# A change to a kernel

A Trainium2 kernel in raw Bass. Each change is traced through the code before it is run; then its result is given, and at the end why.

## The inputs

From the reference program:

~~~python
D_MODEL = 2048
BATCH = 1
SEQ = 256
DEPTH = 1
DEC_BATCH = 8
DEC_SEQ = 1
PAST_LEN = 2048
PAGE_SIZE = 128
POOL_WINDOWS = (2, 4, 8, 16)
POOL_GROUPS = 4
POOL_DIM = D_MODEL
POOL_GC = POOL_DIM // POOL_GROUPS
POOL_BUF = 15
D_INNER = 2 * D_MODEL
SSD_HEAD_DIM = 64
SSD_HEADS = D_INNER // SSD_HEAD_DIM
SSD_GROUPS = 8
SSD_HPG = SSD_HEADS // SSD_GROUPS
D_STATE = 128
CONV_WIDTH = 4
CONV_DIM = D_INNER + 2 * SSD_GROUPS * D_STATE
SSD_CHUNK = 128
N_MEM = 256
MEM_HEADS = 4
MEM_HEAD_DIM = 128
MEM_DIM = MEM_HEADS * MEM_HEAD_DIM
D_FF = -(-8 * D_MODEL // (3 * 256)) * 256
IN_DIM = POOL_DIM + D_INNER + CONV_DIM + SSD_HEADS + 2 * D_MODEL
SPLIT_1 = POOL_DIM
SPLIT_2 = SPLIT_1 + D_INNER
SPLIT_3 = SPLIT_2 + CONV_DIM
SPLIT_4 = SPLIT_3 + SSD_HEADS
SPLIT_5 = SPLIT_4 + D_MODEL
ALPHA = (2 * DEPTH) ** 0.25
BETA = (8 * DEPTH) ** -0.25
LN_EPS = 1e-5
RMS_EPS = 1e-5
kernel_name = 'hybrid_pool_ssd_memory_decoder_step'
~~~

The reference program's inputs, by name, type and shape:

~~~text
x_prompt: float32 [1, 256, 2048]
x_sample: float32 [8, 1, 2048]
mem_prompt: float32 [1, 256, 2048]
state_ssd: float32 [1, 8, 64, 64, 128]
state_conv: float32 [1, 8, 3, 6144]
state_pool: float32 [1, 8, 15, 2048]
cache_mem_k: float32 [1, 8, 256, 4, 128]
cache_mem_v: float32 [1, 8, 256, 4, 128]
w_in: float32 [1, 2048, 16448]
w_pool: float32 [1, 4, 512, 512]
pool_scale: float32 [1, 2048]
w_pool_br: float32 [1, 2048, 2048]
conv_w: float32 [1, 4, 6144]
conv_b: float32 [1, 6144]
dt_bias: float32 [1, 64]
a_log: float32 [1, 64]
d_skip: float32 [1, 64]
ssd_norm_w: float32 [1, 4096]
w_ssd_br: float32 [1, 4096, 2048]
w_out: float32 [1, 2048, 2048]
ln_mix_g: float32 [1, 2048]
ln_mix_b: float32 [1, 2048]
w_mq: float32 [1, 2048, 512]
w_mk: float32 [1, 2048, 512]
w_mv: float32 [1, 2048, 512]
w_mo: float32 [1, 512, 2048]
ln_mem_g: float32 [1, 2048]
ln_mem_b: float32 [1, 2048]
w_ffn_gate: float32 [1, 2048, 5632]
w_ffn_up: float32 [1, 2048, 5632]
w_ffn_down: float32 [1, 5632, 2048]
ln_ffn_g: float32 [1, 2048]
ln_ffn_b: float32 [1, 2048]
~~~

## The kernel

This version passes the check below. Parts that the changes do not touch are left out, as marked.

~~~python
from contextlib import ExitStack, contextmanager
import math
import numpy as np
import concourse.bass as bass
from concourse import mybir
F32 = mybir.dt.float32
F32R = mybir.dt.float32r
ALU = mybir.AluOpType
ACT = mybir.ActivationFunctionType
AX_X = mybir.AxisListType.X
P = 128
D_MODEL = 2048
SEQ = 256
NSAMP = 8
T = SEQ + NSAMP
KT = D_MODEL // P
WINDOWS = (2, 4, 8, 16)
POOL_HIST = 15
GROUPS = 8
# ... lines 20 to 24 left out
CONV_DIM = D_INNER + 2 * GROUPS * D_STATE
CT = CONV_DIM // P
CPG = CT // GROUPS
XPG = 4
YT = D_INNER // P
N_MEM = 256
MH = 4
MHD = 128
MEM_DIM = MH * MHD
D_FF = -(-8 * D_MODEL // (3 * 256)) * 256
FT = D_FF // P
ALPHA = 2 ** 0.25
LN_EPS = 1e-5
RMS_EPS = 1e-5
RING = 4
UNIT = 1024
# ... lines 41 to 57 left out
U_Q = 2 * 4
U_MO = 8
# ... lines 60 to 67 stand in the diff
SPLIT_IN_SSD = 14
N_UNITS = GROUPS * (U_BCX + U_Z) + U_UP + U_POOL + U_BRA + U_BRB + U_OUT + U_MEM + U_Q + U_MO + U_F1 + U_F2
class Tally:
    def __init__(self):
        self.base, self.k, self.per, self.reg = 0, 0, 0, None
    def add(self, n=1):
        self.k += n
        return self.now()
    def now(self, less=0):
        v = self.base + self.k - less
        return v if self.reg is None else self.reg * self.per + v
# ... lines 79 to 83 left out
def rounds(eng, n, tallies, per):
    with eng.Fori(0, n) as i:
        frozen = {}
        for name, p in per.items():
            t = tallies[name]
            t.base, t.k, t.per, t.reg = t.base + t.k, 0, p, i
        for name, t in tallies.items():
            if name not in per:
                frozen[name] = t.k
        yield i
        for name, p in per.items():
            assert tallies[name].k == p, (name, tallies[name].k, p)
        for name, t in tallies.items():
            assert name in per or t.k == frozen.get(name, 0), (name, t.k)
    for name, p in per.items():
        t = tallies[name]
        t.base, t.k, t.reg = t.base + n * p, 0, None
# ... lines 101 to 108 left out
def plan_pooling():
# ... lines 110 to 115 left out
    events, block, unit, item = [], 0, 0, 0
    for kind, i in order:
        e = Event(kind, i, block, unit, item)
        block, unit, item = block + len(e.blocks), e.end, item + e.tiles
        events.append(e)
    read = {}
# ... lines 122 to 129 left out
def flat(ap):
    return ap.rearrange("p a b -> p (a b)")
def build(nc, a, o):
    ctx = ExitStack()
    with ctx:
        def sem(name):
            return ctx.enter_context(nc.semaphore(name))
        def alloc(stack, name, shape, dt=F32):
            return stack.enter_context(nc.sbuf_tensor("sb_" + name, shape, dt))
        def overlay(skip, **tensors):
            out = []
            with ExitStack() as s:
                if skip:
                    alloc(s, f"skip_{next(iter(tensors))}", [P, skip // 4])
                for name, (shape, *dt) in tensors.items():
                    out.append(alloc(s, name, shape, *dt))
            return out
# ... lines 147 to 157 stand in the diff
        eps = alloc(ctx, "eps", [P, 3])
        pivot = alloc(ctx, "pivot", [P, T], F32R)
        dtxc = alloc(ctx, "dtxc", [P, GROUPS * NSAMP, XPG])
        decc = alloc(ctx, "decc", [P, GROUPS * NSAMP, XPG])
        def vcol(name, i, n=1):
            if isinstance(i, int):
                return vec[:, VEC_AT[name] + i:VEC_AT[name] + i + n]
            return vec[:, bass.ds(i + VEC_AT[name], n)]
        GP = [ctx.enter_context(nc.psum_tensor(f"G{k}", [P, 2, 512], F32)) for k in range(2)]
        MP = [ctx.enter_context(nc.psum_tensor(f"M{k}", [P, 2, 512], F32)) for k in range(2)]
        G = [[GP[k][:, j, :] for j in range(2)] for k in range(2)]
        M = [MP[j // 2][:, j % 2, :] for j in range(4)]
        SETS = [G[0], G[1], [M[2], M[3]], [M[0], M[1]]]
        PAIRS = [GP[0], GP[1], MP[1], MP[0]]
        def attended(h):
            return (M[2], M[3], G[0][0], M[0])[h][:, 0:SEQ]
        YB = 2 * YT * T * 4
        yH, yL = overlay(0, yH=([P, YT, T], F32R), yL=([P, YT, T], F32R))
        (zs, cumbc, xdt, BT, CTt, cbm, cmask, E, MM, Btok, bcs, R, cacc, dttok, ncum, wtok, dts, chist) = overlay(
            YB, zs=([P, XPG, T],), cumbc=([P, HPG, SEQ],), xdt=([P, 2, HPG * 64],),
            BT=([P, T],), CTt=([P, T],), cbm=([P, 384],), cmask=([P, 384],), E=([P, 2, 384],),
            MM=([P, 3, 384],), Btok=([P, 2, P],), bcs=([NSAMP, 2 * P],),
            R=([P, 2, CONV_W - 1 + T],), cacc=([P, 2, T],), dttok=([P, 2, HEADS],), ncum=([P, 2, HEADS],),
# ... lines 181 to 190 stand in the diff
        dtx_bc = cumbc[:, 0, :].rearrange("p (s i) -> p s i", i=XPG)
        xs = resid[:, 0:XPG, :]
        yg = resid[:, XPG:2 * XPG, :]
        wdt, hist, hpool, S, dAtok, pcol, pxs, ctmp = overlay(
# ... lines 195 to 212 left out
        sums, squares, KTm, Vn, mean, lrstd, memH, memL, memraw, PT, ssT, sP, sPT, smx, snm, srs, sri = overlay(
# ... lines 214 to 216 left out
            sP=([32, N_MEM],), sPT=([P, 2, 32],), smx=([P, 9],), snm=([P, 9],), srs=([P, 9],), sri=([P, 9],))
        kc, qT = overlay(YB, kc=([P, MH, NSAMP, N_MEM],), qT=([P, MH, T],))
        (vc,) = overlay(YB, vc=([P, MH, NSAMP, 2, MHD],))
        oH, oL = overlay(0, oH=([P, MH, T], F32R), oL=([P, MH, T], F32R))
        AT_MEM = (2 * 4 * T + 2 * MH * N_MEM + 2 * T) * 4
        (Pe,) = overlay(AT_MEM + 2 * KT * N_MEM * 4, Pe=([P, 2 * MH, N_MEM],))
        sums3, squares3, mean2, lrstd2, hH, hL, hf, sgF, outer, bcb = overlay(
# ... lines 224 to 229 stand in the diff
        MEAN, RSTD = [mean, mean2, mean2], [lrstd, lrstd2, lrstd2]
        STAT = [G[1], [M[0], M[1]], [M[0], M[1]]]
# ... lines 232 to 235 left out
        landed = [sem(f"landed{k}") for k in range(RING)]
        hi_ready, lo_ready, used = sem("hi_ready"), sem("lo_ready"), sem("used")
        in_x, in_misc = [sem(f"in_x{c}") for c in range(4)], sem("in_misc")
        act_step, dve_step = sem("act_step"), sem("dve_step")
        s = {n: sem(n) for n in (
            "fst_free bcp_ready ss_in0 ss_in1 ss_in2 ss_in3 sc_in0 sc_in1 sc_in2 sc_in3 ss_used bc_ps sy_base ssq_ready ssq_ps ssd_ready sy_ready syh_ready syl_ready b_in0 b_in1 pool_past seg_ready w_sum y2_ready kv_out tails_out x_hi x_lo dt_psum dt_z dt_exp dt_u dt_ln dt_ready dA_tok_ps dA_tok cum_ps cum_sb cumt_ps "
            "pre_exp pre_done scr_out dts_in ones_set "
            "raw_ready conv_done xbc_ready xtok_ps btok_ps btok_sb bc_rows cb_ps xdt_ready e_ready m_ready "
# ... lines 244 to 250 stand in the diff
        block = ctx.enter_context(nc.Block())
        @block.sync
# ... lines 253 to 268 left out
        def _(pe):
            t = Tallies()
            pe.sem_inc(used, RING)
# ... lines 272 to 278 left out
            def unit(plan):
                u = t["unit"]
                assert u.base % RING == 0 and (u.reg is None or u.per % RING == 0)
                slot = u.k % RING
                pe.wait_ge(lo_ready, u.add() + RING)
                for p in plan:
                    last = mm3(slot, *p)
                last.then_inc(used, 1)
            def block_units(H, L, kts, out, n=T, between=None, before=None):
                for q in range(0, kts, 4):
                    if before:
                        before(q // 4)
                    unit([(kk * BLK + j * P, H[:, q + kk, 0:n], L[:, q + kk, 0:n], out[j][:, 0:n],
                           q + kk == 0, q + kk == kts - 1) for kk in range(4) for j in range(2)])
                    if between:
                        between(q // 4)
            def bc_units(out, before=None):
                for j in range(2):
# ... lines 297 to 303 stand in the diff
                for k in range(KT):
                    last = pe.matmul(M[0][0:HEADS, 0:T], wdt[:, k, :], resid[:, k, :], start=k == 0, stop=k == KT - 1)
                last.then_inc(s["dt_psum"], 1)
            def decays(part):
# ... lines 308 to 314 left out
                elif part == 1:
                    pe.wait_ge(s["dA_tok"], 2)
                    pe.wait_ge(s["ones_set"], 1)
# ... lines 318 to 437 left out
            with rounds(pe, 7, t, dict(unit=12, sgm=2, br_read=2)):
                branch(yH, yL, YT)
            def pivot_sum(n):
# ... lines 441 to 450 stand in the diff
                    if b >= 2:
                        pe.wait_ge(s["res_ready"], 8 * n + b - 1)
                    out = SETS[first + b % 2]
                    def before(q):
# ... lines 455 to 458 left out
                        if b and q == kts // 4 - 1:
                            less_pivot(n, out)
# ... lines 461 to 474 stand in the diff
                pe.wait_ge(s["res_ready"], 8 * n + 8)
                add(STAT[n][0], resid[:, KT - 2:KT, :], 1).then_inc(s["ln_sum"], 1)
                pe.wait_ge(s["dsq_ready"], 8 * n + 8)
                add(STAT[n][1], SQUARES[n][:, 1], 1).then_inc(s["ln_sq"], 1)
            project(0, mixH, mixL, KT, 2, lambda q: pe.wait_ge(s["mix_lo"], 2 * KT + 4 * (q + 1)))
# ... lines 480 to 488 stand in the diff
                pe.wait_ge(s[f"kc_in{h // 2}"], 16)
                for m in range(2):
# ... lines 491 to 532 left out
            def values(b, out, between=None):
                for q in range(4):
                    slot = t["unit"].k % RING
                    pe.wait_ge(lo_ready, t["unit"].add() + RING)
# ... lines 537 to 544 left out
                            last = pe.matmul(o_, mL, wH, start=False, stop=k == KT - 1)
                    last.then_inc(used, 1)
                    between(q)
# ... lines 548 to 554 stand in the diff
                for h in range(MH):
                    for b in range(2):
                        last = pe.matmul(M[h][:, b * N_MEM:b * N_MEM + N_MEM], qT[:, h, b * P:b * P + P], KTm[:, h, :],
# ... lines 558 to 584 left out
            for b in range(8):
                if b >= 3:
                    pe.wait_ge(s["res_ready"], 8 + b - 2)
# ... lines 588 to 590 left out
                unit([(kk * BLK + j * P, oH[:, kk, :], oL[:, kk, :], out[j][:, 0:T],
                       kk == 0, b == 0 and kk == 3) for kk in range(4) for j in range(2)])
                if b == 2:
                    for k in (1, 2):
# ... lines 595 to 608 stand in the diff
        @block.scalar
        def _(act):
            t = Tallies()
            def step(ins):
                ins.then_inc(act_step, 1)
                act.wait_ge(act_step, t["step"].add())
            def split(n):
                u = t["unit"]
                assert u.base % RING == 0 and (u.reg is None or u.per % RING == 0)
                for _ in range(n):
                    slot = u.k % RING
                    lap = u.base // RING + u.k // RING + 1
                    if u.reg is not None:
                        lap = u.reg * (u.per // RING) + lap
                    act.wait_ge(landed[slot], lap * 16)
                    act.wait_ge(used, u.add())
                    act.activation(whi[:, slot, :], raw[:, slot, :], ACT.Copy).then_inc(hi_ready, 1)
            def finished(units):
# ... lines 627 to 633 stand in the diff
            split(3)
            def raws(outs):
                for j in range(2):
                    n = t["raw"]
                    if n.reg is not None or n.k >= 2:
                        act.wait_ge(s["conv_done"], n.now(1))
# ... lines 640 to 642 left out
            def silus(dests):
                for j in range(2):
                    c = t["conv"]
                    act.wait_ge(s["conv_done"], c.add())
                    act.activation(dests[j], cacc[:, (c.k - 1) % 2, :], ACT.Silu).then_inc(s["xbc_ready"], 1)
            def z_block(j):
                finished(4)
                for k in range(2):
                    act.activation(zs[:, 2 * j + k, :], SETS[j][k][:, 0:T], ACT.Silu).then_inc(s["z_ready"], 1)
            def heads(h0):
                for h in (h0, h0 + 1):
                    act.wait_ge(s["seg_ready"], START["seg_ready"] + t["e"].add())
# ... lines 655 to 783 left out
            def merge():
# ... lines 785 to 787 left out
                for j in range(2):
                    act.wait_ge(s["br_read"], START["br_read"] + t["br"].now(1 - j))
# ... lines 790 to 797 left out
            act.activation(sqs, CS[:, :, :], ACT.Square).then_inc(s["ssq_ready"], 1)
            gate(norm=sample_norm)
            merge()
            with rounds(act, 7, t, dict(unit=12, done=12, br=2, mf=2)):
                gate()
# ... lines 803 to 809 stand in the diff
                else:
                    act.wait_ge(s["res_ready"], 8 * n + b + 1)
                if b >= 3:
                    act.wait_ge(s["dsq_added"], DSQ[n] - DSQ_OF[n] + b - 2)
                dst = SUMS[n][:, 1] if b == 0 else SQUARES[n][:, b % 2]
                act.activation(dst, resid[:, 2 * b:2 * b + 2, :], ACT.Square).then_inc(s["dsq_ready"], 1)
            def ln_mean(n):
                act.wait_ge(s["ln_sum"], n + 1)
                act.activation(MEAN[n][:, :], STAT[n][0][:, 0:T], ACT.Copy, scale=1.0 / D_MODEL)
                act.activation(RSTD[n][:, :], STAT[n][0][:, 0:T], ACT.Square, scale=1.0 / D_MODEL).then_inc(s["mean_ready"], 1)
            def ln_sd(n):
                act.wait_ge(s["var_ready"], n + 1)
                act.activation(RSTD[n][:, :], RSTD[n][:, :], ACT.Sqrt, bias=eps[:, 1:2]).then_inc(s["lsd_ready"], 1)
            def sqrt_table():
                act.activation(eps[:, 2:3], eps[:, 1:2], ACT.Sqrt)
            def ln_affine(n, c):
                which = ("mix", "mem", "ffn")[n]
                act.wait_ge(s["zn_ready"], 4 * n + c + 1)
                for k in range(4 * c, 4 * c + 4):
                    last = act.activation(resid[:, k, :], resid[:, k, :], ACT.Identity, scale=vcol(f"ln_{which}_g", k),
                                          bias=vcol(f"ln_{which}_b", k))
# ... lines 831 to 842 stand in the diff
                    act.wait_ge(s[f"mem_in{c % 2}"], 16 * (c // 2) + 16)
                    act.activation(flat(memH[:, 4 * c:4 * c + 4, :]), memraw[:, c % 2, :], ACT.Copy)\
# ... lines 845 to 849 left out
                t["done"].add(4)
                if b:
                    ln_squares(0, b - 1)
# ... lines 853 to 859 stand in the diff
                    act.activation(Vn[:, m, b * BLK:b * BLK + BLK], SETS[3 * b][m][:, 0:BLK], ACT.Copy)\
                       .then_inc(s["vn_ready"], 1)
# ... lines 862 to 882 stand in the diff
            split(4)
            queries(1)
            def exps(h):
                act.wait_ge(s["mx_ready"], h + 1)
                for b in range(2):
                    n = 2 * h + b
                    act.activation(Pe[:, n, :], M[h][:, b * N_MEM:b * N_MEM + N_MEM], ACT.Exp, bias=snm[:, n:n + 1],
                                   scale=MHD ** -0.5, accum_out=srs[:, n:n + 1]).then_inc(s["p_ready"], 1)
# ... lines 891 to 894 left out
            act.activation(flat(ssT[:, :, :]), G[1][0][:, 0:64], ACT.Copy).then_inc(s["ss_sb"], 1)
            split(1)
            act.wait_ge(s["smx_ready"], 1)
            act.activation(sP[:, :], G[1][0][0:32, 64:64 + N_MEM], ACT.Exp, bias=snm[0:32, 8:9],
                           scale=MHD ** -0.5, accum_out=srs[0:32, 8:9]).then_inc(s["sp_exp"], 1)
            split(2)
            values(0)
            def transposed(h):
# ... lines 903 to 905 left out
                act.activation(PT[:, h % 2, :], G[1 - h % 2][1][:, :], ACT.Copy).then_inc(s["pt_ready"], 1)
            def output_high(h):
                act.wait_ge(s["o_ps"], h + 1)
                act.activation(oH[:, h, 0:SEQ], attended(h), ACT.Copy).then_inc(s["o_hi"], 1)
            split(1)
            act.wait_ge(s["spt_ps"], 1)
            act.activation(flat(sPT[:, :, :]), G[1][0][:, 320:384], ACT.Copy).then_inc(s["spt_sb"], 1)
# ... lines 913 to 922 left out
            act.wait_ge(s["so_ps"], MH)
            act.activation(oH[:, :, SEQ:T], G[1][0][:, 384:384 + MH * NSAMP].rearrange("p (h b) -> p h b", h=MH), ACT.Copy)\
# ... lines 925 to 931 stand in the diff
                if b == 1:
# ... lines 933 to 944 stand in the diff
                    act.wait_ge(s["st_done"], t["std"].add() + START["st_done"] - 2)
                    for i in range(XPG):
# ... lines 947 to 953 stand in the diff
                    if with_states:
                        outers(r, 0)
                    finished(4)
                    act.wait_ge(s["h_read"], START["h_read"] + t["h"].now())
                    for j in range(2):
                        act.activation(sgF[:, j, :], SETS[0][j][:, 0:T], ACT.Silu).then_inc(s["sgm"], 1)
                    split(4)
# ... lines 961 to 970 stand in the diff
            for b in range(8):
                if b == 1:
# ... lines 973 to 985 left out
        def _(dve):
            t = Tallies()
            def step(ins):
                ins.then_inc(dve_step, 1)
                dve.wait_ge(dve_step, t["step"].add())
            def mark(ins):
                ins.then_inc(dve_step, 1)
                return t["step"].add()
            def after(count):
                dve.wait_ge(dve_step, count)
            def split(n):
                u = t["unit"]
                for _ in range(n):
                    slot = u.k % RING
                    dve.wait_ge(hi_ready, u.add())
                    dve.tensor_tensor(wlo[:, slot, :], raw[:, slot, :], whi[:, slot, :].bitcast(F32), ALU.subtract)\
                       .then_inc(lo_ready, 1)
            def finished(units):
                dve.wait_ge(used, t["done"].add(units) + RING)
# ... lines 1005 to 1016 stand in the diff
            def conv_block():
                n = t["raw"]
                if n.reg is not None or n.k >= 2:
                    dve.wait_ge(s["xbc_ready"], n.now())
# ... lines 1021 to 1033 left out
                for k in range(CONV_W - 1):
                    for j in range(2):
                        if k:
                            after(marks[j])
                        ins = dve.scalar_tensor_tensor(out=cacc[:, j, 0:SEQ], in0=R[:, j, k:k + SEQ], scalar=w(k, j),
# ... lines 1039 to 1127 left out
            def group(last=False):
# ... lines 1129 to 1155 left out
                for b in range(2):
                    ins = dve.tensor_tensor(xdt[:, b, :].rearrange("p (h c) -> p h c", h=HPG),
# ... lines 1158 to 1166 left out
                for i in range(XPG):
                    split(1)
                    if i < 2:
                        for k in (2 * i, 2 * i + 1):
                            ins = dve.scalar_tensor_tensor(out=yg[:, k, 0:SEQ], in0=xs[:, k, 0:SEQ],
# ... lines 1172 to 1209 left out
                for i in range(XPG):
                    dve.wait_ge(s["yh_ready"], t["yh"].add())
                    one = (lambda x: x[:, gx + i, 0:SEQ]) if isinstance(gx, int) else (
# ... lines 1213 to 1336 left out
            def merge():
                i = t["mh"].now()
                dve.wait_ge(s["sgm"], START["sgm"] + t["sg"].add(2))
# ... lines 1340 to 1355 left out
            with rounds(dve, 7, t, dict(unit=12, done=12, sg=2, br=2, step=2, mh=2)):
                split(12)
                merge()
# ... lines 1359 to 1367 stand in the diff
                                             op0=ALU.mult, op1=ALU.add).then_inc(s["res_ready"], 1)
            def both(v):
                return v[:, :].rearrange("p (o t) -> p o t", o=1).to_broadcast([P, 2, T])
# ... lines 1371 to 1377 stand in the diff
                acc = SUMS[n][:, 0]
                if b == 1:
                    dve.wait_ge(s["first_ready"], n + 1)
# ... lines 1381 to 1387 stand in the diff
            def add_squares(n, b):
                dve.wait_ge(s["dsq_ready"], 8 * n + b + 1)
                if b >= 2:
                    dve.wait_ge(s["dsq_added"], DSQ[n] - DSQ_OF[n] + b - 1)
                acc = SUMS[n][:, 1]
                dve.tensor_tensor(acc, acc, SQUARES[n][:, b % 2], ALU.add).then_inc(s["dsq_added"], 1)
            def fold(n):
                after(t["sum_at"].k)
                dve.wait_ge(s["dsq_added"], DSQ[n])
                for k in range(2):
                    dve.tensor_tensor(SUMS[n][:, k, 0], SUMS[n][:, k, 0], SUMS[n][:, k, 1], ALU.add).then_inc(s["dsum_ready"], 1)
            for b in range(8):
                if b % 2:
                    c = b // 2
                    dve.wait_ge(s["mem_hi"], c + 1)
                    dve.tensor_tensor(flat(memL[:, 4 * c:4 * c + 4, :]), memraw[:, c % 2, :],
                                      flat(memH[:, 4 * c:4 * c + 4, :]).bitcast(F32), ALU.subtract).then_inc(s["mem_lo"], 1)
# ... lines 1405 to 1415 left out
            def chunk(c):
                return resid[:, 4 * c:4 * c + 4, :]
            def spread(v):
                return v[:, :].rearrange("p (o t) -> p o t", o=1).to_broadcast([P, 4, T])
            def ln_variance(n):
                dve.wait_ge(s["mean_ready"], n + 1)
                dve.wait_ge(s["ln_sq"], n + 1)
                dve.scalar_tensor_tensor(out=RSTD[n][:, :], in0=STAT[n][1][:, 0:T], scalar=1.0 / D_MODEL, in1=RSTD[n][:, :],
                                         op0=ALU.mult, op1=ALU.subtract).then_inc(s["var_ready"], 1)
            def ln_rstd(n):
                dve.wait_ge(s["lsd_ready"], n + 1)
# ... lines 1427 to 1429 left out
            def ln_scale(n, c):
                step(dve.tensor_tensor(chunk(c), chunk(c), spread(RSTD[n]), ALU.mult))
# ... lines 1432 to 1445 stand in the diff
            t["done"].add(16)
            for h in range(MH):
# ... lines 1448 to 1477 left out
            dve.wait_ge(s["o_hi"], 3)
            dve.tensor_tensor(oL[:, :, SEQ:T], G[1][0][:, 384:384 + MH * NSAMP].rearrange("p (h b) -> p h b", h=MH),
# ... lines 1480 to 1485 stand in the diff
                    first_less_pivot(1)
                finished(1)
# ... lines 1488 to 1504 stand in the diff
                    dve.wait_ge(s["out_ready"], t["out"].add())
                    for i in range(XPG):
                        col = decc[:, bass.ds(r * 4 + (2 * c + b), 1), i:i + 1].rearrange("p a b -> p (a b)")
# ... lines 1508 to 1514 stand in the diff
                    if with_states:
                        states(r, 0)
# ... lines 1517 to 1520 left out
                    dve.wait_ge(s["sgm"], START["sgm"] + t["sg"].add(2))
                    i = t["h"].now()
                    dve.wait_ge(s["h_hi"], START["h_hi"] + t["h"].now())
                    for j in range(2):
                        dve.tensor_tensor(hf[:, j, :], SETS[1][j][:, 0:T], sgF[:, j, :], ALU.mult).then_inc(s["h_read"], 1)
                    for j in range(2):
                        dve.wait_ge(s["h_hi"], START["h_hi"] + t["h"].add())
                        m = lambda x: flat(x[:, bass.ds(i + j, 1), :])
                        dve.tensor_tensor(m(hL), hf[:, j, :], m(hH).bitcast(F32), ALU.subtract).then_inc(s["h_lo"], 1)
# ... lines 1530 to 1546 left out
        def _(pool):
# ... lines 1548 to 1598 left out
            done, last = (GROUPS - 2) * NSAMP, (GROUPS - 1) * NSAMP
# ... lines 1600 to 1678 left out
def kernel(**inputs):
# ... lines 1680 to 1685 left out
    def cols(w, g, n):
# ... lines 1687 to 1741 left out
    ins = {n: nc.dram_tensor(f"in_{n}", v.shape, mybir.dt.from_np(v.dtype), kind="ExternalInput").ap() for n, v in arrays.items()}
# ... lines 1743 to 1759 left out
~~~

## The check

Each version is built for the chip and then run in the instruction-level simulator with its race detector on. The run must end, and the outputs must be finite and agree with the reference within bounds. A version can fail by a data race, a semaphore race, a deadlock, NaN or inf, wrong values, a read of memory that it has not written, or a refusal by the build. The simulator fills memory that was never written with NaN and refuses most reads of bytes that still belong to an earlier tile. The race detector takes semaphore waits and drains, with what follows from them, as order. Queue order serves between TensorE's matmuls and transposes, except in the row-tile case below; on another engine it does not order a compute instruction's write after an earlier compute instruction's read, whatever the distance. It also counts as data races, when nothing orders them, two engines on one PSUM bank and 32-partition quadrant, reads included; two matmuls from different row tiles of one tiling mode into one bank and quadrant; and two Pool instructions in which different Q7 cores both read or both write the same 16 partitions, the cores being counted from each operand's start partition. A wait on an engine's compute instruction covers its earlier compute instructions. Most reads of SBUF or PSUM bytes last written under another tensor's name are refused, padding included.

## Change 1, to the kernel above

~~~diff
--- before.py
+++ after.py
@@ -60,8 +60,8 @@
 U_F1 = (FT // 2) * 8
 U_F2 = 8 * (FT // 4)
 N_MISC = 9
-DSQ_OF = [7, 6, 6]
-DSQ = [7, 13, 19]
+DSQ_OF = [7, 7, 6]
+DSQ = [7, 14, 20]
 START = {"sgm": 1, "br_read": 1, "h_read": 1, "h_hi": 1, "seg_ready": 1,
          "fst_free": 1, "st_done": 3}
 STEPS = 23
@@ -147,11 +147,12 @@
         raw = alloc(ctx, "raw", [P, RING, UNIT])
         whi = alloc(ctx, "whi", [P, RING, UNIT], F32R)
         wlo = alloc(ctx, "wlo", [P, RING, UNIT], F32R)
-        xH = alloc(ctx, "xH", [P, KT, T], F32R)
-        xL = alloc(ctx, "xL", [P, KT, T], F32R)
+        xH = alloc(ctx, "xH", [P, KT, T + 2], F32R)
+        xL = alloc(ctx, "xL", [P, KT, T + 2], F32R)
         resid = alloc(ctx, "resid", [P, KT, T])
         ident = alloc(ctx, "ident", [P, P])
-        ones = alloc(ctx, "ones", [P, P])
+        ones_r = alloc(ctx, "ones", [P, P], F32R)
+        ones = ones_r[:, :].bitcast(F32)
         vec = alloc(ctx, "vec", [P, NVEC])
         rc = alloc(ctx, "rc", [P, 4, 16])
         phs = alloc(ctx, "phs", [P, KT, NSAMP])
@@ -181,10 +182,9 @@
             wtok=([P, 2, HEADS],), dts=([P, YT, 2 * NSAMP],), chist=([P, CT, NSAMP],))
         SG = GROUPS * NSAMP
         KEEP = YB + (2 * KT * T + 4 * T + KT * 23 + 2 * T) * 4
-        xsamp, zsamp, bcp, tails = overlay(
-            KEEP, xsamp=([P, SG, XPG],), zsamp=([P, SG, XPG],), bcp=([P, SG],), tails=([P, CT, 11],))
-        CS, prod = overlay(KEEP + (2 * XPG + 1) * SG * 4, CS=([P, SG, XPG],), prod=([P, XPG, P],))
-        (mean128,) = overlay(KEEP + (2 * XPG + 1 + XPG) * SG * 4 + 3 * P * 4, mean128=([P, P], F32R))
+        xsamp, zsamp, tails, bcp = overlay(
+            KEEP, xsamp=([P, SG, XPG],), zsamp=([P, SG, XPG],), tails=([P, CT, 11],), bcp=([P, SG],))
+        CS, prod = overlay(KEEP + 2 * XPG * SG * 4, CS=([P, SG, XPG],), prod=([P, XPG, P],))
         sqs = flat(prod[:, 0:2, :]).rearrange("p (s i) -> p s i", i=XPG)
         srstd = prod[:, 2, 0:SG]
         rstd = E[:, 0, 0:SEQ]
@@ -224,6 +224,7 @@
             0, sums3=([P, 2, 2, T],), squares3=([P, 2, 2, T],), mean2=([P, T],), lrstd2=([P, T],), hH=([P, FT, T], F32R),
             hL=([P, FT, T], F32R), hf=([P, 2, T],), sgF=([P, 2, T],),
             outer=([P, 2, XPG, P],), bcb=([P, 2, 2 * P],))
+        (cols,) = overlay(2 * UNIT * 4, cols=([P, 2, 2, 2],))
         (st,) = overlay(0, st=([P, 2, 2, XPG, P],))
         sums2, squares2 = overlay(AT_MEM, sums2=([P, 2, 2, T],), squares2=([P, 2, 2, T],))
         SUMS, SQUARES = [sums, sums2, sums3], [squares, squares2, squares3]
@@ -244,7 +245,7 @@
             "y_done xw_ready st_ps fst_ready z_ready out_ready st_done sq_ready sq_sum rms_ps sd_ready "
             "y3_ready yh_ready yl_ready cum_in bc_out st_in0 st_in1 st_out0 st_out1 fst_out "
             "uraw pool_f mix_hi mix_lo wp_ready sgm br_read res_ready "
-            "mean128 pv_sum pivot_ready first_ready pv_used dsum_ready lsq_ready dsq_ready dsq_added ln_sum ln_sq mean_ready var_ready lsd_ready zn_ready xn_ready "
+            "pv_sum pivot_ready first_ready pv_used dsum_ready dsq_ready dsq_added ln_sum ln_sq mean_ready var_ready lsd_ready zn_ready xn_ready gb_hi gd_hi gd_lo cols_ready fixed "
             "mem_in0 mem_in1 mem_hi mem_lo kt_ready vn_ready kc_in0 kc_in1 vc_in0 vc_in1 smx_ready q_ready sc_ps mx_ready p_ready pn_ready "
             "pt_ps pt_ready o_ps o_hi o_lo ss_ps ss_sb sst_ps sp_exp sp_n spt_ps spt_sb so_ps "
             "h_read h_hi h_lo outs").split()}
@@ -297,7 +298,7 @@
                     for q in (0, 8):
                         if before and j == 0:
                             before(q)
-                        unit([(kk * P, xH[:, q + kk, :], xL[:, q + kk, :], out[j][:, 0:T],
+                        unit([(kk * P, xH[:, q + kk, 0:T], xL[:, q + kk, 0:T], out[j][:, 0:T],
                                q + kk == 0, q + kk == KT - 1) for kk in range(8)])
             def step_sizes():
                 pe.wait_ge(in_misc, N_MISC * 16)
@@ -441,10 +442,9 @@
                 pe.wait_ge(s["res_ready"], 8 * n + 1)
                 pe.matmul(STAT[n][0][:, 0:T], ones[:, :], resid[:, 0, :], start=True, stop=True).then_inc(s["pv_sum"], 1)
             def less_pivot(n, out, stop=False):
-                pe.wait_ge(s["mean128"], 1)
                 pe.wait_ge(s["pivot_ready"], n + 1)
                 for j in range(2):
-                    last = pe.matmul(out[j][:, 0:T], mean128[:, :], pivot[:, :], start=False, stop=stop)
+                    last = pe.matmul(out[j][:, 0:T], ones_r[:, :], pivot[:, :], start=False, stop=stop)
                 return last
             def project(n, H, L, kts, first, ready):
                 for b in range(8):
@@ -461,14 +461,14 @@
                     block_units(H, L, kts, out, before=before)
             def ln_folded(n):
                 for k, name in enumerate(("ln_sum", "ln_sq")):
-                    pe.wait_ge(s["dsum_ready"], k + 1)
+                    pe.wait_ge(s["dsum_ready"], 2 * n + k + 1)
                     pe.matmul(STAT[n][k][:, 0:T], ones[:, :], SUMS[n][:, k, 0, :], start=True, stop=True).then_inc(s[name], 1)
             def ln_sums(n):
                 def add(bank, tiles, k, of=2):
                     for j in range(2):
                         last = pe.matmul(bank[:, 0:T], ones[:, :], tiles[:, j, :], start=k == 0 and j == 0, stop=k == 1 and j == 1)
                     return last
-                pe.wait_ge(s["dsum_ready"], n + 2)
+                pe.wait_ge(s["dsum_ready"], 2 * n + 1)
                 add(STAT[n][0], SUMS[n][:, 0], 0)
                 pe.wait_ge(s["dsq_added"], DSQ[n])
                 add(STAT[n][1], SUMS[n][:, 1], 0)
@@ -480,9 +480,8 @@
             pe.wait_ge(s["mem_lo"], 4)
             pe.wait_ge(s["sgm"], START["sgm"] + t["sgm"].now())
             pe.wait_ge(s["br_read"], START["br_read"] + t["br_read"].now())
-            block_units(memH, memL, KT, SETS[0], n=N_MEM, between=lambda q: ln_folded(0) if q == 2 else None)
-            pe.wait_ge(s["lsd_ready"], 1)
-            block_units(memH, memL, KT, SETS[1], n=N_MEM)
+            block_units(memH, memL, KT, SETS[0], n=N_MEM, between=lambda q: ln_folded(0) if q == 1 else None)
+            block_units(memH, memL, KT, SETS[2], n=N_MEM)
             X = G[1][0]
             def sample_scores(h):
                 pe.wait_ge(s["q_ready"], h + 1)
@@ -548,7 +547,7 @@
             for b in range(2):
                 if b == 1:
                     pe.wait_ge(s["kt_ready"], MH)
-                block_units(xH, xL, KT, SETS[2 + b], before=lambda q: pe.wait_ge(s["x_lo"], 4 + q + 1),
+                block_units(xH, xL, KT, SETS[3 - b], before=lambda q: pe.wait_ge(s["x_lo"], 4 + q + 1),
                             between=lambda q: sample_scores(q - 1) if b == 1 and q in (1, 2) else None)
             def scores():
                 pe.wait_ge(s["q_ready"], MH)
@@ -595,14 +594,19 @@
                         less_pivot(1, SETS[k], stop=True).then_inc(s["pv_used"], 1)
                 elif b > 2:
                     less_pivot(1, out, stop=True).then_inc(s["pv_used"], 1)
-            ln_sums(1)
-            with rounds(pe, FT // 2, t, dict(unit=8, sgm=2, h_read=2)):
+            def pair(between=None, **kw):
                 pe.wait_ge(s["sgm"], START["sgm"] + t["sgm"].now())
-                block_units(xH, xL, KT, SETS[0], before=lambda q: pe.wait_ge(s["x_lo"], 8 + q + 1))
+                block_units(xH, xL, KT, SETS[0], between=between, **kw)
+                kw.pop("before", None)
                 pe.wait_ge(s["h_read"], START["h_read"] + t["h_read"].now())
-                block_units(xH, xL, KT, SETS[1])
+                block_units(xH, xL, KT, SETS[1], **kw)
                 t["sgm"].add(2)
                 t["h_read"].add(2)
+            pe.wait_ge(s["res_ready"], 8 + 7)
+            pair(n=T + 2, before=lambda q: pe.wait_ge(s["gd_lo"], 4 * (q + 1)), between=lambda q: ln_folded(1) if q == 2 else None)
+            pair(n=T + 2)
+            with rounds(pe, FT // 2 - 2, t, dict(unit=8, sgm=2, h_read=2)):
+                pair(before=lambda q: pe.wait_ge(s["x_lo"], 8 + q + 1))
             project(2, hH, hL, FT, 0, lambda q: pe.wait_ge(s["h_lo"], 4 * (q + 1)))
             ln_sums(2)
             assert t["unit"].now() == N_UNITS, (t["unit"].now(), N_UNITS)
@@ -627,7 +631,7 @@
                 act.wait_ge(used, t["done"].add(units) + RING)
             for c in range(4):
                 act.wait_ge(in_x[c], 16)
-                act.activation(flat(xH[:, 4 * c:4 * c + 4, :]), flat(resid[:, 4 * c:4 * c + 4, :]),
+                act.activation(xH[:, 4 * c:4 * c + 4, 0:T], resid[:, 4 * c:4 * c + 4, :],
                                ACT.Copy).then_inc(s["x_hi"], 1)
                 if c == 1:
                     split(1)
@@ -803,7 +807,7 @@
                 merge()
             def ln_pivot(n):
                 act.wait_ge(s["pv_sum"], n + 1)
-                act.activation(pivot[:, :], STAT[n][0][:, 0:T], ACT.Copy, scale=-1.0 / P).then_inc(s["pivot_ready"], 1)
+                act.activation(pivot[:, :], STAT[n][0][:, 0:T], ACT.Copy, scale=-1.0 / (P * P)).then_inc(s["pivot_ready"], 1)
             def ln_squares(n, b):
                 if b == 0:
                     act.wait_ge(s["first_ready"], n + 1)
@@ -831,12 +835,10 @@
                     if k % 2:
                         last.then_inc(s["xn_ready"], 1)
             def ln_high(n, c):
-                ln_affine(n, c)
                 act.wait_ge(s["xn_ready"], 8 * n + 2 * c + 2)
-                act.activation(flat(xH[:, 4 * c:4 * c + 4, :]), flat(resid[:, 4 * c:4 * c + 4, :]), ACT.Copy)\
+                act.activation(xH[:, 4 * c:4 * c + 4, 0:T], resid[:, 4 * c:4 * c + 4, :], ACT.Copy)\
                    .then_inc(s["x_hi"], 1)
             sqrt_table()
-            act.activation(mean128[:, :], ones[:, :], ACT.Copy, scale=1.0 / P).then_inc(s["mean128"], 1)
             for b in range(8):
                 if b % 2:
                     c = b // 2
@@ -853,7 +855,7 @@
             def keys(b):
                 finished(4)
                 for j in range(2):
-                    act.activation(KTm[:, 2 * b + j, :], SETS[b][j][:, 0:N_MEM], ACT.Copy).then_inc(s["kt_ready"], 1)
+                    act.activation(KTm[:, 2 * b + j, :], SETS[2 * b][j][:, 0:N_MEM], ACT.Copy).then_inc(s["kt_ready"], 1)
             def values(b):
                 finished(4)
                 for m in range(2):
@@ -862,21 +864,18 @@
             def queries(b):
                 finished(4)
                 for j in range(2):
-                    act.activation(qT[:, 2 * b + j, :], SETS[2 + b][j][:, 0:T], ACT.Copy).then_inc(s["q_ready"], 1)
+                    act.activation(qT[:, 2 * b + j, :], SETS[3 - b][j][:, 0:T], ACT.Copy).then_inc(s["q_ready"], 1)
             ln_squares(0, 7)
-            split(3)
+            split(2)
             ln_mean(0)
             split(1)
             ln_sd(0)
+            split(1)
             keys(0)
-            split(1)
-            ln_high(0, 0)
-            split(1)
-            ln_high(0, 1)
-            split(1)
-            ln_high(0, 2)
-            split(1)
-            ln_high(0, 3)
+            for c in range(4):
+                ln_affine(0, c)
+                ln_high(0, c)
+                split(1)
             keys(1)
             split(4)
             queries(0)
@@ -925,7 +924,13 @@
                .then_inc(s["o_hi"], 1)
             output_high(2)
             output_high(3)
+            def gain_high(b):
+                for k in (2 * b, 2 * b + 1):
+                    act.activation(xH[:, k, 0:T], resid[:, k, :], ACT.Copy, scale=vcol("ln_mem_g", k)).then_inc(s["gd_hi"], 1)
             sqrt_table()
+            for k, name in enumerate(("ln_mem_g", "ln_mem_b")):
+                act.activation(xH[:, :, T + k:T + k + 1], vcol(name, 0, KT).rearrange("p (k o) -> p k o", o=1), ACT.Copy)\
+                   .then_inc(s["gb_hi"], 1)
             act.wait_ge(s["kv_out"], 32)
             for b in range(8):
                 split(1)
@@ -933,12 +938,48 @@
                     ln_pivot(1)
                 if b:
                     ln_squares(1, b - 1)
+                    gain_high(b - 1)
             ln_squares(1, 7)
+            gain_high(7)
             t["done"].add(8)
+            def columns(k):
+                finished(4)
+                act.activation(cols[:, k], PAIRS[k][:, :, T:T + 2], ACT.Copy).then_inc(s["cols_ready"], 1)
+            def silu_fixed(p):
+                for j in range(2):
+                    act.wait_ge(s["fixed"], 4 * p + j + 1)
+                    act.activation(sgF[:, j, :], sgF[:, j, :], ACT.Silu, bias=cols[:, 0, j, 1:2]).then_inc(s["sgm"], 1)
+            def hidden_high():
+                i = t["h"].now()
+                for j in range(2):
+                    act.wait_ge(s["h_read"], START["h_read"] + t["h"].add())
+                    act.activation(flat(hH[:, bass.ds(i + j, 1), :]), hf[:, j, :], ACT.Copy).then_inc(s["h_hi"], 1)
+            split(2)
             ln_mean(1)
+            split(1)
             ln_sd(1)
+            columns(0)
+            split(1)
+            silu_fixed(0)
+            ln_affine(1, 0)
+            split(1)
+            ln_affine(1, 1)
+            split(2)
+            columns(1)
+            split(1)
+            hidden_high()
+            split(2)
+            ln_affine(1, 2)
+            split(2)
+            columns(0)
+            silu_fixed(1)
+            ln_affine(1, 3)
             for c in range(4):
+                split(1)
+                act.wait_ge(used, t["done"].now() + c + 1 + RING)
                 ln_high(1, c)
+            columns(1)
+            hidden_high()
             def outers(r, c):
                 act.wait_ge(s[f"b_in{c}"], t[f"b_in{c}"].add() * 16)
                 for b in range(2):
@@ -947,7 +988,7 @@
                         col = dtxc[:, bass.ds(r * 4 + (2 * c + b), 1), i:i + 1].rearrange("p a b -> p (a b)")
                         last = act.activation(outer[:, b, i, :], bcb[:, c, b * P:b * P + P], ACT.Copy, scale=col)
                     last.then_inc(s["out_ready"], 1)
-            for n, with_states in ((16, True), (FT // 2 - 16, False)):
+            for n, with_states in ((16, True), (FT // 2 - 18, False)):
                 extra = dict(std=4, b_in0=1, b_in1=1) if with_states else {}
                 with rounds(act, n, t, dict(unit=8, done=8, h=2, **extra)) as r:
                     split(4)
@@ -961,10 +1002,7 @@
                     if with_states:
                         outers(r, 1)
                     t["done"].add(4)
-                    i = t["h"].now()
-                    for j in range(2):
-                        act.wait_ge(s["h_read"], START["h_read"] + t["h"].add())
-                        act.activation(flat(hH[:, bass.ds(i + j, 1), :]), hf[:, j, :], ACT.Copy).then_inc(s["h_hi"], 1)
+                    hidden_high()
             act.wait_ge(s["st_out0"], 16 * 16)
             act.wait_ge(s["st_out1"], 16 * 16)
             sqrt_table()
@@ -1005,12 +1043,14 @@
             dve.memset(eps[:, 0:1], RMS_EPS)
             dve.memset(eps[:, 1:2], LN_EPS)
             dve.memset(R[:, :, 0:CONV_W - 1], 0.0)
-            dve.memset(ones[:, :], 1.0).then_inc(s["ones_set"], 1)
+            one = mark(dve.memset(MM[:, 0, 0:P], 1.0))
+            after(one)
+            dve.tensor_copy(ones_r[:, :], MM[:, 0, 0:P]).then_inc(s["ones_set"], 1)
             dve.sem_inc(lo_ready, RING)
             for c in range(4):
                 dve.wait_ge(s["x_hi"], c + 1)
-                dve.tensor_tensor(flat(xL[:, 4 * c:4 * c + 4, :]), flat(resid[:, 4 * c:4 * c + 4, :]),
-                                  flat(xH[:, 4 * c:4 * c + 4, :]).bitcast(F32), ALU.subtract).then_inc(s["x_lo"], 1)
+                dve.tensor_tensor(xL[:, 4 * c:4 * c + 4, 0:T], resid[:, 4 * c:4 * c + 4, :],
+                                  xH[:, 4 * c:4 * c + 4, 0:T].bitcast(F32), ALU.subtract).then_inc(s["x_lo"], 1)
                 if c == 1:
                     split(1)
             split(3)
@@ -1359,9 +1399,9 @@
             def residual(n, b, pair, parts=False):
                 two = resid[:, 2 * b:2 * b + 2, :]
                 if parts:
-                    step(dve.scalar_tensor_tensor(out=two, in0=xH[:, 2 * b:2 * b + 2, :].bitcast(F32), scalar=ALPHA,
+                    step(dve.scalar_tensor_tensor(out=two, in0=xH[:, 2 * b:2 * b + 2, 0:T].bitcast(F32), scalar=ALPHA,
                                                   in1=pair[:, :, 0:T], op0=ALU.mult, op1=ALU.add))
-                    dve.scalar_tensor_tensor(out=two, in0=xL[:, 2 * b:2 * b + 2, :].bitcast(F32), scalar=ALPHA, in1=two,
+                    dve.scalar_tensor_tensor(out=two, in0=xL[:, 2 * b:2 * b + 2, 0:T].bitcast(F32), scalar=ALPHA, in1=two,
                                              op0=ALU.mult, op1=ALU.add).then_inc(s["res_ready"], 1)
                 else:
                     dve.scalar_tensor_tensor(out=two, in0=two, scalar=ALPHA, in1=pair[:, :, 0:T],
@@ -1371,7 +1411,8 @@
             def first_less_pivot(n):
                 dve.wait_ge(s["pivot_ready"], n + 1)
                 dve.wait_ge(s["res_ready"], 8 * n + 1)
-                dve.tensor_tensor(resid[:, 0:2, :], resid[:, 0:2, :], both(pivot).bitcast(F32), ALU.add)\
+                dve.scalar_tensor_tensor(out=resid[:, 0:2, :], in0=both(pivot).bitcast(F32), scalar=float(P),
+                                         in1=resid[:, 0:2, :], op0=ALU.mult, op1=ALU.add)\
                    .then_inc(s["first_ready"], 1)
             def add_tiles(n, b, last=6):
                 dve.wait_ge(s["res_ready"], 8 * n + b + 1)
@@ -1381,7 +1422,7 @@
                 else:
                     after(t["sum_at"].k)
                 ins = dve.tensor_tensor(acc, resid[:, 0:2, :] if b == 1 else acc, resid[:, 2 * b:2 * b + 2, :], ALU.add)
-                if b == last and n:
+                if b == last and n == 2:
                     ins.then_inc(s["dsum_ready"], 1)
                 else:
                     t["sum_at"].k = mark(ins)
@@ -1432,14 +1473,17 @@
                 dve.tensor_tensor(chunk(c), chunk(c), spread(MEAN[n]), ALU.add).then_inc(s["zn_ready"], 1)
             def ln_low(n, c):
                 dve.wait_ge(s["x_hi"], 4 * n + c + 5)
-                dve.tensor_tensor(flat(xL[:, 4 * c:4 * c + 4, :]), flat(chunk(c)),
-                                  flat(xH[:, 4 * c:4 * c + 4, :]).bitcast(F32), ALU.subtract).then_inc(s["x_lo"], 1)
-            split(3)
+                dve.tensor_tensor(xL[:, 4 * c:4 * c + 4, 0:T], chunk(c),
+                                  xH[:, 4 * c:4 * c + 4, 0:T].bitcast(F32), ALU.subtract).then_inc(s["x_lo"], 1)
+            split(2)
             ln_variance(0)
             split(1)
             ln_rstd(0)
+            ln_scale(0, 0)
+            split(1)
             for c in range(4):
-                ln_scale(0, c)
+                if c < 3:
+                    ln_scale(0, c + 1)
                 split(1)
                 ln_low(0, c)
             split(8)
@@ -1480,6 +1524,16 @@
                               oH[:, :, SEQ:T].bitcast(F32), ALU.subtract).then_inc(s["o_lo"], 1)
             output_low(2, 4)
             output_low(3, 5)
+            def gain_low(b):
+                for k in (2 * b, 2 * b + 1):
+                    dve.wait_ge(s["gd_hi"], k + 1)
+                    dve.scalar_tensor_tensor(out=xL[:, k, 0:T], in0=resid[:, k, :], scalar=vcol("ln_mem_g", k),
+                                             in1=xH[:, k, 0:T].bitcast(F32), op0=ALU.mult, op1=ALU.subtract)\
+                       .then_inc(s["gd_lo"], 1)
+            for k, name in enumerate(("ln_mem_g", "ln_mem_b")):
+                dve.wait_ge(s["gb_hi"], k + 1)
+                dve.tensor_tensor(xL[:, :, T + k:T + k + 1], vcol(name, 0, KT).rearrange("p (k o) -> p k o", o=1),
+                                  xH[:, :, T + k:T + k + 1].bitcast(F32), ALU.subtract)
             for b in range(8):
                 split(1)
                 if b == 1:
@@ -1488,17 +1542,60 @@
                 if b:
                     dve.wait_ge(s["pv_used"], b)
                 residual(1, b, PAIRS[b % 3])
-                if 0 < b < 7:
+                if b:
                     add_tiles(1, b)
                 if b >= 2:
                     add_squares(1, b - 1)
+                if b:
+                    gain_low(b - 1)
+            add_squares(1, 7)
+            gain_low(7)
+            fold(1)
+            def fix(k, out):
+                dve.wait_ge(s["cols_ready"], t["cols"].add())
+                finished(4)
+                step(dve.tensor_tensor(out[:, :, :], PAIRS[k][:, :, 0:T], both(RSTD[1]), ALU.mult))
+                for j in range(2):
+                    dve.scalar_tensor_tensor(out=out[:, j, :], in0=MEAN[1][:, :], scalar=cols[:, k, j, 0:1], in1=out[:, j, :],
+                                             op0=ALU.mult, op1=ALU.add).then_inc(s["fixed"], 1)
+                t["fixed"].add(2)
+            def up_fixed():
+                dve.wait_ge(s["h_hi"], START["h_hi"] + t["h"].now())
+                fix(1, hf)
+                dve.wait_ge(s["sgm"], START["sgm"] + t["sg"].add(2))
+                dve.wait_ge(s["fixed"], t["fixed"].now())
+                for j in range(2):
+                    dve.scalar_tensor_tensor(out=hf[:, j, :], in0=hf[:, j, :], scalar=cols[:, 1, j, 1:2], in1=sgF[:, j, :],
+                                             op0=ALU.add, op1=ALU.mult).then_inc(s["h_read"], 1)
+            def hidden_low():
+                i = t["h"].now()
+                for j in range(2):
+                    dve.wait_ge(s["h_hi"], START["h_hi"] + t["h"].add())
+                    m = lambda x: flat(x[:, bass.ds(i + j, 1), :])
+                    dve.tensor_tensor(m(hL), hf[:, j, :], m(hH).bitcast(F32), ALU.subtract).then_inc(s["h_lo"], 1)
+            split(2)
             ln_variance(1)
+            split(1)
             ln_rstd(1)
+            split(1)
+            fix(0, sgF)
             ln_scale(1, 0)
+            split(1)
+            ln_scale(1, 1)
+            split(3)
+            up_fixed()
+            hidden_low()
+            split(2)
+            ln_scale(1, 2)
+            split(2)
+            fix(0, sgF)
+            ln_scale(1, 3)
             for c in range(4):
-                if c < 3:
-                    ln_scale(1, c + 1)
+                split(1)
+                if c == 3:
+                    up_fixed()
                 ln_low(1, c)
+            hidden_low()
             def states(r, c):
                 dve.wait_ge(s[f"st_in{c}"], t[f"s_in{c}"].add() * 16)
                 for b in range(2):
@@ -1508,7 +1605,7 @@
                         ins = dve.scalar_tensor_tensor(out=st[:, c, b, i, :], in0=st[:, c, b, i, :], scalar=col,
                                                        in1=outer[:, b, i, :], op0=ALU.mult, op1=ALU.add)
                     ins.then_inc(s["st_done"], 1)
-            for n, with_states in ((16, True), (FT // 2 - 16, False)):
+            for n, with_states in ((16, True), (FT // 2 - 18, False)):
                 extra = dict(out=4, s_in0=1, s_in1=1) if with_states else {}
                 with rounds(dve, n, t, dict(unit=8, done=8, sg=2, h=2, **extra)) as r:
                     split(4)
~~~

### Trace

**Step 1. The hunks in order.**
- `DSQ_OF`, `DSQ`: counts for `dsq_added` become 7, 14, 20.
- `xH`, `xL` gain two columns. `ones` becomes an F32 view of `ones_r`.
- `bcp` moves behind `tails`. `CS` and `prod` start 256 bytes lower. `mean128` goes.
- New `cols` overlay at byte 8192. Semaphores `mean128`, `lsq_ready` go; `gb_hi gd_hi gd_lo cols_ready fixed` come.
- PE: `less_pivot` uses `ones_r`; `ln_folded`/`ln_sums` thresholds change; second key block goes to `SETS[2]`; queries to `SETS[3 - b]`; two peeled FFN pairs with n=266; loop of 20.
- ACT: pivot scale, split order, `gain_high`, `columns`, `silu_fixed`, `hidden_high`.
- DVE: `ones` through `MM`, `gain_low`, `fold(1)`, `fix`, `up_fixed`, `hidden_low`.

**Step 2. Pivot algebra.** Each partition of `STAT[n][0]` holds S. `pivot` is now -S/P². `ones_r` sums 128 of them to -S/P, as 1/P times -S/P did. `first_less_pivot` multiplies by P and adds, again -S/P. The values agree for all three n.

**Step 3. `ones`.** DVE writes 1.0 to `MM[:, 0, 0:P]`, waits through `after(one)`, copies to `ones_r` and increments `ones_set`. The PE waits `ones_set` in `decays`, before any pivot. The bytes are written as F32R under their own name and read through its view. Later writers of `MM` are left out, but they belong to the group work, which depends on later DVE increments such as `x_lo`; those cover the copy.

**Step 4. Overlay arithmetic.** SG=64, CT=48. From KEEP: xsamp 0..1024, zsamp 1024..2048, tails 2048..4160, bcp 4160..4416. `CS` is 2048..3072, `prod` 3072..5120. Does `bcp` collide? It lies in `prod[:, 2]`, beginning at 4096, and overlaps `srstd` (4096..4352). Formerly `bcp` was disjoint from both `CS` and `prod`. It is harmless only if `bcp` is consumed before `prod` is written, with an ordering wait. The lines that read `bcp` and write `prod` are left out, so this stays open. The end falls 256 bytes, which equals the growth of `xH` plus `xL` (128 each), so space does not grow there.

**Step 5. `cols`.** Bytes 8192..8224 lie just past `st` (8192 bytes), inside `oL` (4224..8448) and `squares3`. `columns(0)` first does `finished(4)`, and PE order puts the memory output matmuls that read `oL` earlier. `squares3` is used only for n=2, after all fixes. No clash.

**Step 6. LN 0 and banks.** `ln_folded(0)` runs after unit 2 into G[1]; it waits `dsum_ready` 1 and 2, from `fold(0)`. Could the second key block overwrite M[2], M[3] before `residual(0, 6)` has read them? `fold` follows all residual adds, so its increment closes that. The removed `lsd_ready` wait protected G[1]; that block no longer writes G[1]. Queries b=0 use M[0], M[1]; b=1 uses M[2], M[3] after `kt_ready` MH, the key reads. Sample scores write G[1] after `x_lo`, hence after the statistics reads. ACT and DVE both split 2+1+1+4=8, as before.

**Step 7. Squares and sums for n=1.** `add_squares(1, 1..7)` makes 7 increments, 8..14. `fold(1)` waits 14, then gives `dsum_ready` 3 and 4; the PE waits 3 and 4. For n=2, `add_tiles` b=6 gives 5; `ln_sums` waits 5. DSQ[2]=20 matches six more.

**Step 8. Deadlock in pair 0?** ACT has `split(2)`, then `ln_mean(1)`, which needs `ln_folded(1)` after the third unit (`q == 2`). `columns(0)` needs four units after only three splits. With no lead this would hang. The lead must be a multiple of 4, because the rounds assert `u.base % RING == 0` and the old code had no split between the output loop and the FFN rounds. ACT issues one plus three splits at the start, before any block, and `used` starts at RING, which fits a standing lead of four. Left-out lines could lower it, but none is shown doing so. With lead four, ACT split k of this phase waits for PE unit k; `ln_mean` after 2 then waits for 3, whose weights are ready. ACT reaches 3, 7, 12, 16 splits at its four `columns`; DVE has 4, 8, 12, 16 at its fixes. DVE's fourth split needs ACT's fourth, issued after `columns(0)`, and that needs only PE unit 4. No cycle.

**Step 9. Pair inputs.** PE waits `gd_lo` 4, 8, 12, 16; `gain_low` gives one per tile, 16 in all. Its earlier column writes at T and T+1 are covered, and `gb_hi` plus `gd_hi` cover ACT's. G[0] was last read by `residual(1, 6)`, which makes `res_ready` 15; the PE waits 15. G[1] was read by `residual(1, 7)`, before `gain_low(7)`, so `gd_lo` 16 covers it. An output of 266 fp32 columns fits one bank.

**Step 10. The fixes.** `fix` forms raw*rstd + MEAN*cols0, where `ln_scale` adds MEAN after the rstd product, so the sign agrees. Bias cols1 enters through Silu or the final add. `fixed` goes 1,2 / 3,4 / 5,6 / 7,8; `silu_fixed(1)` waits 5 and 6. `cols_ready` precedes each DVE read of the same banks. The scalar operands are [P, 1].
- `cols[:, 0]` rewritten by ACT after its own bias read: `hidden_high` waits `h_read`, which follows DVE's `sgm` wait. Ordered.
- `hf` rewritten by DVE after `hidden_low`: the `step` in the second `fix(0, sgF)` completes first; ACT's read is covered by `h_hi`.
- `resid` scaled by DVE after its own `gain_low` reads: the `step` in `fix` lies between, and `gd_hi` covers ACT.

**Step 11. Rewriting `xH`/`xL`.** At c, `done` is 12, so ACT waits used 12+c+1+RING: the second-half unit of pair 1 reading tiles 4c..4c+3. `ln_low` waits `x_hi`, inheriting that. DVE's c=3 `up_fixed` waits `columns(1)`, which ACT reaches after `ln_high(1, 3)`; that needs `xn_ready` 16 from ACT's own affine. The PE's round waits `x_lo` 9..12, `sgm` and `h_read` plus 4, all supplied. Rounds are 2+16+4=22=FT/2, and hidden tiles 0..3 precede index 4.

**Step 12. Weighing.** No printed line gives a fault. The riskiest printed new access is ACT's overwrite of `xH` chunks still used by pair 1, closed by `act.wait_ge(used, t["done"].now() + c + 1 + RING)`. What remains open is `bcp` under `prod`, where a race or stale-name read would appear, and the lead of four. The forecast is a pass.

Verdict before the run: it passes the check (chance of passing: 75 in 100).

### Result

The version passed the check. It also gave the right result on a Trainium2 chip.

## Why change 1 passed

A near version read memory that it had not written, or went out of bounds:

~~~text
RuntimeError: Attempt to read data for sbuf tensor sb_mean128 (id: 51) accessed memory that's potentially conflicting with
  - sb_bcb (line 138, 
~~~

From that version to this one (the hunks that bear on the fault; 5 others are left out):

~~~diff
--- before.py
+++ after.py
@@ -185,5 +186,4 @@
             KEEP, xsamp=([P, SG, XPG],), zsamp=([P, SG, XPG],), tails=([P, CT, 11],), bcp=([P, SG],))
         CS, prod = overlay(KEEP + 2 * XPG * SG * 4, CS=([P, SG, XPG],), prod=([P, XPG, P],))
-        (mean128,) = overlay(KEEP + 3 * XPG * SG * 4 + 3 * P * 4, mean128=([P, P], F32R))
         sqs = flat(prod[:, 0:2, :]).rearrange("p (s i) -> p s i", i=XPG)
         srstd = prod[:, 2, 0:SG]
@@ -221,8 +221,9 @@
         AT_MEM = (2 * 4 * T + 2 * MH * N_MEM + 2 * T) * 4
         (Pe,) = overlay(AT_MEM + 2 * KT * N_MEM * 4, Pe=([P, 2 * MH, N_MEM],))
-        sums3, squares3, mean2, lrstd2, hH, hL, hf, sgF, outer, bcb, cols = overlay(
+        sums3, squares3, mean2, lrstd2, hH, hL, hf, sgF, outer, bcb = overlay(
             0, sums3=([P, 2, 2, T],), squares3=([P, 2, 2, T],), mean2=([P, T],), lrstd2=([P, T],), hH=([P, FT, T], F32R),
             hL=([P, FT, T], F32R), hf=([P, 2, T],), sgF=([P, 2, T],),
-            outer=([P, 2, XPG, P],), bcb=([P, 2, 2 * P],), cols=([P, 2, 2, 2],))
+            outer=([P, 2, XPG, P],), bcb=([P, 2, 2 * P],))
+        (cols,) = overlay(2 * UNIT * 4, cols=([P, 2, 2, 2],))
         (st,) = overlay(0, st=([P, 2, 2, XPG, P],))
         sums2, squares2 = overlay(AT_MEM, sums2=([P, 2, 2, T],), squares2=([P, 2, 2, T],))
@@ -245,5 +246,5 @@
             "y3_ready yh_ready yl_ready cum_in bc_out st_in0 st_in1 st_out0 st_out1 fst_out "
             "uraw pool_f mix_hi mix_lo wp_ready sgm br_read res_ready "
-            "mean128 pv_sum pivot_ready first_ready pv_used dsum_ready dsq_ready dsq_added ln_sum ln_sq mean_ready var_ready lsd_ready zn_ready xn_ready gb_hi gd_hi gd_lo cols_ready fixed "
+            "pv_sum pivot_ready first_ready pv_used dsum_ready dsq_ready dsq_added ln_sum ln_sq mean_ready var_ready lsd_ready zn_ready xn_ready gb_hi gd_hi gd_lo cols_ready fixed "
             "mem_in0 mem_in1 mem_hi mem_lo kt_ready vn_ready kc_in0 kc_in1 vc_in0 vc_in1 smx_ready q_ready sc_ps mx_ready p_ready pn_ready "
             "pt_ps pt_ready o_ps o_hi o_lo ss_ps ss_sb sst_ps sp_exp sp_n spt_ps spt_sb so_ps "
@@ -840,5 +840,4 @@
                    .then_inc(s["x_hi"], 1)
             sqrt_table()
-            act.activation(mean128[:, :], ones[:, :], ACT.Copy, scale=1.0 / P).then_inc(s["mean128"], 1)
             for b in range(8):
                 if b % 2:
~~~

The easy break is the constant behind `less_pivot`, read for n = 2 as late as `project(2, ...)`. This change lowers `prod` by 256 bytes. The near version kept `mean128` aligned with `prod[:, 3]`, at KEEP + 4608.

With YB = 67584, KEEP is 109184, so that `mean128` covered 113792..114304. In the FFN overlay `bcb` covers 111808..113856, which gives 64 shared bytes. The near version's `cols`, at 113856..113888, lay inside `mean128` too.

The message refuses a read of `sb_mean128` over `sb_bcb`. The likely reader is `mean128[:, :]` in `less_pivot(2, ...)`, after the `bcb` loads. Before the change `mean128` began at KEEP + 4864 = 114048, which is 192 bytes past `bcb`.

Here `pe.matmul(out[j][:, 0:T], ones_r[:, :], pivot[:, :], ...)` reads a tensor allocated outside every overlay. The scale `-1.0 / (P * P)` and the later `scalar=float(P)` keep both results at -S/P. The small `cols` moves to byte 8192, past `st` and clear of `outer` and `bcb`. The refusal rule comes from the stated check and the message; the offsets come from the code.

The trace in hindsight. The forecast was right. Steps 2 and 3 decide it: they show that `ones_r` with a rescaled `pivot` is correct and written before use. They do not say why `mean128` had to go, and step 4 adds up the 256-byte shift without comparing it with `bcb`. Step 12 therefore ranks the `xH` overwrite as riskiest, which the near run does not bear out. Steps 3, 4 and 8 rested in part on left-out lines: later writers of `MM`, the last read of `bcp` before `prod`, and the lead of four. The pass settles these doubts for the simulator's race and memory checks; the chip run gave the right result.

To carry over. When a hand-placed overlay is moved to win space, recompute in bytes each tensor tied to it that is read late, and compare it with every overlay written in between. Here a 256-byte shift turned a 192-byte gap into a 64-byte overlap.
